# A change to a kernel

A Trainium2 kernel in raw Bass. Each change is traced through the code before it is run; then its result is given, and at the end why.

## The inputs

From the reference program:

~~~python
D_MODEL = 1024
BATCH = 1
SEQ = 512
DEPTH = 1
N_META = 16
ATT_HEADS = 4
ATT_HEAD_DIM = 64
ATT_V_DIM = 2 * ATT_HEAD_DIM
REC_HEADS = 4
REC_DK = 128
REC_DV = 128
ATT_WIDTH = ATT_HEADS * ATT_V_DIM
REC_WIDTH = REC_HEADS * REC_DV
MIX_WIDTH = ATT_WIDTH + REC_WIDTH
COL_SIZES = (
    ATT_HEADS * 2 * ATT_HEAD_DIM,
    ATT_HEADS * 2 * ATT_HEAD_DIM,
    ATT_WIDTH,
    REC_HEADS * REC_DK,
    REC_HEADS * REC_DK,
    REC_WIDTH,
    REC_WIDTH,
)
IN_COLS = sum(COL_SIZES)
SPLIT_POINTS = tuple(int(v) for v in np.cumsum(COL_SIZES)[:-1])
Q_BLOCK = 128
REC_CHUNK = 64
ROPE_THETA = 10000.0
PEER_HEADS = 8
PEER_QUERY_DIM = 256
N_KEYS = 128
N_EXPERTS = N_KEYS * N_KEYS
PEER_TOPK = 16
PEER_BLOCK = 128
EPS = 1e-6
DEPTH_2 = 4
N_MIXERS = 3
EXPAND = 2
D_INNER = EXPAND * D_MODEL
POOL_WINDOWS = (2, 4, 8, 16)
N_POOL_GROUPS = len(POOL_WINDOWS)
POOL_GROUP = D_INNER // N_POOL_GROUPS
CONV_WIDTH = 3
N_HEADS = 16
QK_NOPE_DIM = 128
QK_ROPE_DIM = 64
Q_LORA_RANK = 384
def setup_inputs(seed=0):
    out = dict(first_inputs(seed))
    for name, value in second_inputs(seed + 1).items():
        if name != "x":
            out[name + "_2"] = value
    return out
def setup_inputs(seed=0):
    import zlib
    import numpy as np
    out = dict(_drawn_inputs(seed))
    spreads = {}
    factors = {'diff_lambda_k2': 4.173,
     'pool_norm_2': 2.777,
     'pool_scale_2': 3.941,
     'conv_norm_2': 2.79,
     'mla_norm_2': 8.0,
     'mla_q_norm_2': 8.0,
     'mla_kv_norm_2': 8.0,
     'final_norm_2': 2.795}
    for name, (base, spread) in spreads.items():
        noise = np.random.default_rng([zlib.crc32(name.encode()), seed]).standard_normal(out[name].shape)
        drawn = base * np.exp(spread * noise) if base else spread * noise
        out[name] = __import__('jax').numpy.asarray(drawn.astype(out[name].dtype))
    for name, factor in factors.items():
        out[name] = (out[name] * factor).astype(out[name].dtype)
    return out
~~~

## The kernel

This version passes the check below. Parts that the changes do not touch are left out, as marked.

~~~python
import math
from contextlib import ExitStack
import numpy as np
import concourse.bass as bass
from concourse import mybir
F32 = mybir.dt.float32
F32R = mybir.dt.float32r
BF16 = mybir.dt.bfloat16
PARTS = 3
BATCH = 8
I32 = mybir.dt.int32
U32 = mybir.dt.uint32
# ... lines 13 to 15 left out
P = 128
D = 1024
KD = D // P
T = 512
TT = T // P
M = 16
TM = T + M
EPS = 1e-6
BIG_NEG = -1e30
HEADS = 4
LAM_INIT = 0.8 - 0.6 * math.exp(-0.3 * 0)
GLA_LEVELS = 7
# ... lines 28 to 32 left out
KI = DI // P
WINDOWS = (2, 4, 8, 16)
MLA_HEADS = 16
QL, KL = 3, 2
# ... lines 37 to 55 left out
SLAB_AT, N_FIRST = _starts(_FIRST, 0)
# ... lines 57 to 76 left out
TILE_AT, N_TILES = _starts(
    (("ak", 4), ("aq", 4), ("rf", 4), ("av", 5), ("rq", 4), ("ri", 5), ("rg", 4), ("wo", 8), ("wq", 16), ("sk", 16),
     ("hid", KEYS), ("pin0", 32), ("pgrp0", 16), ("pout0", 8), ("cin", 64), ("cout", 8),
     ("mlat", 6), ("mz", 16), ("mqr", 8), ("mhead", 48), ("mout", 8),
     ("pin1", 32), ("pgrp1", 16), ("pout1", 8)), 0)
# ... lines 82 to 98 left out
def _weight_places(tile):
# ... lines 100 to 102 left out
    first = (QL + KL) * i + (QL if x == "k" else 0)
# ... lines 104 to 112 left out
HEAD_SLABS, HEAD_SLAB_LAST = _head_slabs()
def _high_at_step():
    step_of = {j: step for step, tiles in HEAD_TILES_AT.items() for j in tiles}
    out, step = {}, 0
    for x in range(RING, len(HEAD_SLABS) + RING):
        step = max(step + 1 if x > RING else 0, step_of.get(HEAD_SLAB_LAST[x - RING], -1) + 1)
# ... lines 119 to 126 left out
    for step, products in at_step.items():
# ... lines 128 to 136 left out
        s0, t0 = SLAB_AT[name], TILE_AT[name]
# ... lines 138 to 155 left out
    for i in range(KEYS):
        need[U_AT + i] = TILE_AT["hid"] + i + 1
    return need
FREED = _freed()
# ... lines 160 to 166 stand in the diff
STREAMED = ("ffn", "pool0", "conv", "mla", "pool1", "fin2")
AHEAD_OF_NORM = ("mix", "ffn", "pool0", "conv", "mla", "pool1")
RAW_AT, _ = _starts([(name, KD) for name in AHEAD_OF_NORM], 0)
RAW_TILES = dict(mix=4, ffn=6, pool0=4, conv=4, mla=6, pool1=4)
SCALED_AT, _ = _starts([(name, RAW_TILES[name]) for name in AHEAD_OF_NORM], 0)
FIRST_OF = dict(mix="ak", ffn="wq", pool0="pin0", conv="cin", mla="mlat", pool1="pin1")
SPLIT_AT, _ = _starts([(name, n) for name, n in NORMS if name in ("mix", "ffn", "pool0", "conv", "mla", "qlat", "kvlat", "pool1")], 0)
PAR_AT, N_PAR = _starts(
    (("mix", 8), ("ffn", 8), ("fin1", 8), ("pool0", 8), ("pool1", 8), ("conv", 8), ("mla", 8), ("fin2", 8),
# ... lines 176 to 187 left out
        self.eng, self.sem, self.n, self.i, self.per = eng, sem, 0, None, 0
# ... lines 189 to 192 left out
    def wait(self, n=None):
        self.eng.wait_ge(self.sem, at(self.n if n is None else n, self.i, self.per))
# ... lines 195 to 200 left out
def build(nc, a):
    with ExitStack() as ctx:
        psA = ctx.enter_context(nc.psum_tensor("ring_banks", [P, 4, 512], F32))
        psB = ctx.enter_context(nc.psum_tensor("work_banks", [P, 4, 512], F32))
        psBf = psB[:, :, :].rearrange("p b n -> p (b n)")
        top = [0]
        base = (nc.sbuf_base + 255) // 256 * 256
        place = {}
        def region(name, *shape, dtype=F32):
            size = int(np.prod(shape))
            if size >= T and size % 64 == 0:
                top[0] = (top[0] + 63) // 64 * 64
            place[name] = top[0]
            top[0] += (size + 7) // 8 * 8
            assert top[0] <= COLUMNS, (name, top[0])
            return nc.alloc_sbuf_tensor_at(name, [P, *shape], dtype, offset=base + 4 * place[name])[:]
# ... lines 217 to 220 left out
        def sem(name):
            return ctx.enter_context(nc.semaphore(name))
        hT = region("hT", KD, T)
        xn = region("xn", KD, T)
# ... lines 225 to 233 left out
        sq = region("sq", 2, TM)
# ... lines 235 to 238 left out
        ones = region("ones", P)
        const = region("const", N_CONST)
        par = region("par", N_PAR)
        ident = const[:, 0:P]
# ... lines 243 to 245 left out
        def pcol(name, i=0, n=1):
            c = PAR_AT[name] + i
            return par[:, c:c + n]
# ... lines 249 to 251 left out
        def over(name, column, *shape):
            return nc.alloc_sbuf_tensor_at(name, [P, *shape], F32, offset=base + 4 * column)[:]
# ... lines 254 to 260 left out
        gate = region("gate", HEADS, T)
# ... lines 262 to 265 left out
        mixed = raw[:, 0:KD * T].rearrange("p (k t) -> p k t", k=KD)
# ... lines 267 to 270 left out
        qd, kd = lev[0], over("kd", place["ms"], HEADS, TM)
        lb = region("lb", 4, 4)
        el = region("el", HEADS, TT + 1)
        lamc = region("lamc", 8)
# ... lines 275 to 281 left out
        av = region("av", TT + 1, T)
        probs = region("probs", 2, TM)
        lgm = over("levels", place["ropt"], GLA_LEVELS + 1, P)
        wgt = region("wgt", TM)
        wT = region("wT", TT + 1, P)
        smax = region("smax", 2)
        nmax = region("nmax", 2)
        ssum = region("ssum", 2)
        rsum = region("rsum", 2)
# ... lines 291 to 298 stand in the diff
        it_, jt_, gt_ = region("slot_row", T), region("slot_column", T), region("slot_gate", T)
        peer = top[0]
        stage = [region(f"stage{b}", KEYS // 4, 4, STAGE) for b in range(2)]
        ones_at = top[0]
# ... lines 303 to 312 left out
        top[0] = ones_at
        vhi = [region("vhi0", 4, D, dtype=F32R)]
        top[0] = peer
# ... lines 316 to 331 left out
        top[0] = expert
# ... lines 333 to 340 left out
        top[0] = stay
# ... lines 342 to 350 left out
        top[0] = stay
# ... lines 352 to 356 left out
        top[0] = stay
# ... lines 358 to 392 left out
        raw_x = dict(
            mix=raw_parts("mix", (mix_raw, 2 * KD)),
            ffn=raw_parts("ffn", (place["lev0"], 2 * KD)),
            pool0=raw_parts("pool0", (place["vhi0"], KD), (place["gbuf"], 4), (place["ge"], 4)),
            conv=raw_parts("conv", (place["y_lo"], KD), (place["y_hi"], KD)),
            mla=raw_parts("mla", (place["cbuf"], 2 * KD)),
            pool1=raw_parts("pool1", (place["pooled_hi"] + 2 * T, KD), (place["zb"] + 2 * T, KD)))
# ... lines 400 to 421 left out
        m_h = sem("mixed_split")
# ... lines 423 to 426 left out
        done = sem("tile_computed")
        out_ = sem("tile_taken")
        sqr = sem("square_ready")
        squ = sem("square_summed")
        tot = sem("streamed_squares_summed")
        msr = sem("mean_square_ready")
        rtr = sem("root_ready")
        xnr = sem("normed_ready")
# ... lines 435 to 446 left out
        a_p = sem("att_probs")
        a_w = sem("att_weights")
        a_t = sem("att_weights_transposed")
# ... lines 450 to 456 stand in the diff
        g_kd = sem("gla_k_difference")
        g_x = sem("gla_decays_ready")
        g_qs = sem("q_activated")
        g_gs = sem("gate_activated")
        g_l = sem("gla_level_ready")
        g_a = sem("gla_pairs")
        g_c = sem("gla_pairs_copied")
        g_t = sem("gla_k_transposed")
        g_k = sem("gla_k_copied")
        g_u = sem("gla_update")
        g_s = sem("gla_state")
        g_q = sem("gla_k_and_q_ready")
        g_z = sem("gla_pairs_zeroed")
        g_o = sem("gla_out")
        g_oc = sem("gla_out_copied")
# ... lines 472 to 506 left out
        s_out = sem("output_written")
        block = ctx.enter_context(nc.Block())
        def slab(s):
# ... lines 510 to 517 stand in the diff
            return s + 1 - 2 * (s > SLAB_AT["sk"])
        def slab_in(eng, s, i=None, per=RING):
            eng.wait_ge(split_v_ if s in VECTOR_SLABS else split, at(LOW_N[s], i, per))
        @block.sync
        def _(sp):
            def load_slab(src, s, j, i=None):
                if s >= RING:
                    step = 0 if i is None else FREED[s] - FREED[s - RING]
                    sp.wait_ge(done, at(FREED[s - RING], i, step))
                piece = src[j] if i is None else src[bass.ds(i * RING + j, 1)].rearrange("o p n -> p (o n)")
                sp.dma_start(slot[s % RING], piece.rearrange("p (k m) -> p k m", k=8)).then_inc(loaded[s % RING], 16)
            def layer(name, n, first=True):
# ... lines 530 to 536 left out
                if name == "mout":
                    for x in range(RING, n):
                        last, k = OUT_ORDER[8 * (x - RING) + 7]
                        if k == 15:
                            sp.wait_ge(done, TILE_AT["mout"] + last + 1)
# ... lines 542 to 563 left out
            for name, n in _FIRST[1:]:
                layer(name, n)
                if name == "aq":
                    sp.wait_ge(done, TILE_AT["ak"] + 4)
# ... lines 568 to 636 left out
            for name, n in _SECOND:
                layer(name, n, first=name != "pin0")
                if name == "mlat":
                    sp.wait_ge(done, TILE_AT["cout"] + 8)
                    sp.dma_start(posi.bitcast(I32), a["positions"]).then_inc(s_tab2, 16)
            for k in range(KD):
                sp.wait_ge(xnr, NORM_AT["fin2"] + k + 1)
                sp.dma_start(a["out"][:, k, :], xn[:, k, :]).then_inc(s_out, 16)
            sp.wait_ge(s_out, 16 * KD)
        @block.gpsimd
        def _(pool):
            pool.memset(ones, 1.0).then_inc(s_ones, 1)
# ... lines 649 to 669 left out
            pool.tensor_tensor(kd, kd, kk, ALU.mult).then_inc(g_q, 1)
            pool.wait_ge(g_x, 3)
            pool.tensor_tensor(qd, qd, q_rec, ALU.mult).then_inc(g_q, 1)
# ... lines 673 to 684 left out
        def _(pe):
            def norm(name, meta=False):
                n, k0, kn = NORM_I[name], NORM_AT[name], NORM_K[name]
                if n:
                    pe.wait_ge(msr, NORM_I["fin1"] if name == "pool0" else n)
                if name in STREAMED:
                    pe.wait_ge(squ, k0 + kn)
                    if name == "pool0":
                        pe.wait_ge(p_ya, KD)
                        pe.matmul(psB[:, 2, :], ones, ms[:, 0:T], start=True, stop=True)
                    pe.matmul(psB[:, 3, :], ones, newt[:, 0:T], start=True, stop=True).then_inc(tot, 1)
                    return
                for k in range(kn):
                    pe.wait_ge(sqr, k0 + k + 1)
                    if meta:
# ... lines 700 to 713 stand in the diff
                return psA[:, t % RING, :]
            def first_tiles(name):
                s0, t0 = SLAB_AT[FIRST_OF[name]], TILE_AT[FIRST_OF[name]]
                for r in range(RAW_TILES[name]):
                    slab_in(pe, s0 + r)
                    if name == "pool0":
                        pe.wait_ge(p_ya, (t0 + r) % RING + 1)
                    bank = free_bank(t0 + r)
# ... lines 722 to 725 left out
                    mm.then_inc(done, 1)
# ... lines 727 to 730 left out
            def first_tiles_of_all():
# ... lines 732 to 736 left out
                for k in range(8):
# ... lines 738 to 742 left out
                    if k == 7:
                        mm.then_inc(done, 1)
# ... lines 745 to 747 left out
                    pe.wait_ge(sqr, k + 1)
                    pe.matmul(psB[:, 3, :], ones, sq[:, k % 2, 0:T], start=k == 0, stop=k == 7).then_inc(squ, 1)
                for r in range(1, 4):
                    slab_in(pe, s0 + r)
                    for k in range(8):
                        if k == 7:
                            pe.wait_ge(msr, 1)
                            meta_of(r)
                        mm = product(pe, psA[:, r, :], pick(slab(s0 + r), k), raw_x["mix"](k), k == 0, k == 7)
                    mm.then_inc(done, 1)
            def project8(name, n, x=(xh, xlo), meta=False, between=None, fresh=None, done_tiles=0):
                s0, t0 = SLAB_AT[name], TILE_AT[name]
                def tiles(r0, count, i, first=0):
# ... lines 761 to 763 left out
                    for k in range(8):
                        if fresh and r0 == max(done_tiles - 4, 0) and i is None:
                            pe.wait_ge(fresh[0], fresh[1] + k + 1)
                        for r in range(r0, r0 + count):
# ... lines 768 to 773 left out
                            if k == 7:
                                mm.then_inc(done, 1)
# ... lines 776 to 788 left out
                first = 4 if fresh or between else 0
# ... lines 790 to 793 left out
            def project16(name, x, ready, base=0):
                s0, t0 = SLAB_AT[name], TILE_AT[name]
                with pe.Fori(0, 2) as i:
                    for r in range(4):
                        bank = free_bank(t0 + r, i, 4)
# ... lines 799 to 806 left out
            def tokens_first(name, meta_bank, between):
                s0, t0 = SLAB_AT[name], TILE_AT[name]
                for r in range(4):
                    between(r)
                    slab_in(pe, s0 + r)
                    for t in range(TT + 1):
                        if r == 0 and t < TT:
                            free_bank(t0 + t)
                        bank = psA[:, (t0 + t) % RING, :] if t < TT else psB[0:M, meta_bank, :]
# ... lines 816 to 844 left out
            def filler(name, r):
                s0, t = SLAB_AT[name], TILE_AT[name] + r
                pe.wait_ge(out_, t)
                bank = psA[:, 0, :]
                if name == "ri":
                    for k in range(8):
                        if r == 0 and k % 2 == 0:
                            slab_in(pe, s0 + k // 2)
                        w = tuple(v.rearrange("p k m -> p (k m)")[:, k % 2 * 512:k % 2 * 512 + 512] for v in slab(s0 + k // 2))
                        if r < TT:
                            mm = product(pe, bank, pick((xh, xlo), k, slice(r * P, r * P + P)), w, k == 0, k == 7)
                        else:
                            mm = product(pe, bank[0:M, :], pick((xmh, xmlo), k), w, k == 0, k == 7)
                else:
                    slab_in(pe, s0 + r)
                    for k in range(8):
                        mm = product(pe, bank, pick(slab(s0 + r), k), pick((xh, xlo), k, slice(0, T)), k == 0, k == 7)
                mm.then_inc(done, 1)
            def scores(n):
                h, i = divmod(n, TT)
                keys = M + (i + 1) * P
# ... lines 866 to 881 left out
            def turn(n):
# ... lines 883 to 888 left out
                pe.transpose(meta_turned(i), wgt[:, 0:M], ident).then_inc(a_t, 1)
            def weigh(n):
                h, i = divmod(n, TT)
                pe.wait_ge(a_c, n + 1)
                if i == 0 and h:
                    pe.wait_ge(a_oc, h)
# ... lines 895 to 897 left out
                pe.matmul(o, av[0:M, TT, h * P:(h + 1) * P], wT[0:M, TT, :], start=False, stop=True).then_inc(a_o, 1)
            def level(lv, heads):
                if lv < GLA_LEVELS:
                    pe.wait_ge(g_l, lv + 1)
                for h in heads:
                    if HEADS * lv + h >= 2:
                        pe.wait_ge(g_c, HEADS * lv + h - 1)
                    for c in range(TT):
                        if lv < GLA_LEVELS:
                            left = right = lev[lv % 2][:, h, c * P:(c + 1) * P]
                        else:
# ... lines 909 to 914 stand in the diff
                if n in FILL:
                    filler(*FILL[n])
                if 0 <= lv <= GLA_LEVELS:
                    level(lv, (0, 1))
# ... lines 919 to 941 stand in the diff
                        left, right = kdT[0:M, h, TT, :], ri[0:M, TT, h * P:(h + 1) * P]
                    else:
# ... lines 944 to 950 stand in the diff
                for c in range(TT):
                    o = psA[:, h, c * P:(c + 1) * P]
# ... lines 953 to 967 stand in the diff
                    mm = product(pe, psA[:, (t0 + r) % RING, :], pick(slab(s0 + r), k), pick((xh, mixed_lo), k), False, k == 7)
                mm.then_inc(done, 1)
            for r in range(4, 8):
                slab_in(pe, s0 + r)
                bank = free_bank(t0 + r)
                for k in range(8):
                    mm = product(pe, bank, pick(slab(s0 + r), k), pick((xh, mixed_lo), k), k == 0, k == 7)
                mm.then_inc(done, 1)
            first_tiles("ffn")
# ... lines 977 to 981 left out
            for tt in range(TT):
                for b in range(4):
                    bank = free_bank(t0 + 4 * tt + b)
# ... lines 985 to 988 left out
                    mm.then_inc(done, 1)
            def ahead_tile(u, i=None, per=4):
                t = TILE_AT["hid"] + u
                slab_in(pe, U_AT + u, i, per)
                bank = free_bank(t, i, per)
                for k in range(8):
                    mm = product(pe, bank, pick(slab(U_AT + u), k), pick((xh, xlo), k, slice(0, T)), k == 0, k == 7)
                mm.then_inc(done, 1)
            for tt in range(TT):
# ... lines 998 to 1008 left out
                pe.transpose(b[:, 2 * P:3 * P], gates.rearrange("p h k -> p (h k)"), ident).then_inc(p_tp, 1)
# ... lines 1010 to 1059 left out
            def pool_layer(j):
# ... lines 1061 to 1065 left out
                with pe.Fori(0, 2) as i:
                    for r in range(4):
                        slab_in(pe, s0 + r, i)
                        for half in range(2):
                            t = 2 * r + half
                            bank = free_bank(t0 + t, i, 8)
# ... lines 1072 to 1078 left out
            first_tiles("conv")
            project8("cin", 64, fresh=(xnr, NORM_AT["conv"]), done_tiles=4)
            project16("cout", (yh, yb), c_y)
            first_tiles("mla")
# ... lines 1083 to 1094 left out
            for t in range(8):
                bank = free_bank(t0 + t)
# ... lines 1097 to 1104 left out
            def head_tile(j):
                ln, (x, i) = (lat_hi, lat_lo), HEAD_TILES[j]
                bank = psA[:, j % 2, :]
# ... lines 1108 to 1119 left out
            def mla_scores(s):
                p, n = divmod(s, TT)
                keys, here = (n + 1) * P, slice(n * P, (n + 1) * P)
# ... lines 1123 to 1203 left out
        def _(act):
            def slab_high(s, i=None, per=RING):
                act.wait_ge(loaded[s % RING], at(16 * (s // RING + 1), i, 16 * per // RING))
                act.activation(whi[s % RING], slot[s % RING], ACT.Copy).then_inc(whr, 1)
            def lat_squares(name, first):
                act.wait_ge(out_, TILE_AT["mlat"] + first + NORM_K[name])
                for k in range(NORM_K[name]):
                    x = NORM_AT[name] + k
                    act.wait_ge(squ, x - 1)
                    act.activation(sq[:, x % 2, 0:T], lat[:, first + k, :], ACT.Square).then_inc(sqr, 1)
            def root_of(name):
                act.wait_ge(msr, NORM_I[name] + 1)
                w = TM if name == "mix" else T
                act.activation(rt[:, 0:w], ms[:, 0:w], ACT.Abs_reciprocal_sqrt).then_inc(rtr, 1)
            def norm(name, ready=None, during=(), behind=(), takes=None, ahead=()):
                k0, kn = NORM_AT[name], NORM_K[name]
                for k in range(kn):
                    if k0 + k >= 2:
                        act.wait_ge(squ, k0 + k - 1)
# ... lines 1223 to 1226 left out
                    act.activation(sq[:, (k0 + k) % 2, 0:T], hT[:, k, :], ACT.Square).then_inc(sqr, 1)
                    for s in during[k] if during else ():
                        slab_high(s)
                if name == "mix":
                    act.wait_ge(s_meta, 16)
                    act.activation(meta_sq, hM, ACT.Square).then_inc(xm_q, 1)
# ... lines 1233 to 1237 left out
                def high(k):
                    act.wait_ge(xsc, SPLIT_AT[name] + k + 1)
                    act.activation(xh[:, k, :], xn[:, k, :], ACT.Copy).then_inc(xhi, 1)
                if takes:
# ... lines 1242 to 1257 left out
                    slab_high(s + 3)
                    for x in range(4, RAW_TILES[name]):
                        if name == "mla" and x == 4:
                            lat_squares("qlat", 0)
                        takes(x)
                        slab_high(s + x)
# ... lines 1264 to 1277 stand in the diff
            def take(dst, t, i=None, per=0, func=ACT.Copy, rows=P, bank=None):
                act.wait_ge(done, at(t + 1, i, per))
                act.activation(dst, psA[0:rows, t % RING if bank is None else bank, :], func).then_inc(out_, 1)
            def take_key(r):
                act.wait_ge(scl, SCALED_AT["mix"] + r + 1)
                act.activation(kraw[:, r, 0:M], psB[:, r, 0:M], ACT.Copy)
                take_scaled("mix", kraw[:, r, M:TM], r)
            slab_high(0)
# ... lines 1286 to 1288 left out
            act.activation(lamc[:, 6:8], lamc[:, 0:2], ACT.Sigmoid, scale=-1.0).then_inc(s_lame, 1)
# ... lines 1290 to 1294 left out
            for r in range(4):
                act.wait_ge(done, TILE_AT["rf"] + r + 1)
# ... lines 1297 to 1303 left out
            act.wait_ge(done, TILE_AT["av"] + TT + 1)
            for t in range(TT):
                act.activation(av[:, t, :], psA[:, (TILE_AT["av"] + t) % RING, :], ACT.Copy).then_inc(out_, 1)
            act.activation(av[0:M, TT, :], psB[0:M, 3, :], ACT.Copy).then_inc(out_, 1)
            slab_high(SLAB_AT["rq"] + 3)
            def exps(n):
                i = n % TT
                keys = M + (i + 1) * P
# ... lines 1312 to 1314 left out
                for p in range(2):
                    at0 = 2 * T * p
                    mm = act.activation(probs[:, p, 0:keys], psBf[:, at0:at0 + keys], ACT.Exp,
                                        bias=nmax[:, p:p + 1], scale=0.125, accum_out=ssum[:, p:p + 1])
                mm.then_inc(a_p, 1)
            def take_filler(name, r):
                t = TILE_AT[name] + r
                if name == "ri":
# ... lines 1323 to 1328 stand in the diff
                if n in FILL:
                    take_filler(*FILL[n])
                act.wait_ge(a_t, n + 1)
                if n:
                    act.wait_ge(a_o, n)
                act.activation(wT[:, 0:i + 1, :], psB[:, 3, 0:(i + 1) * P].rearrange("p (a b) -> p a b", b=P), ACT.Copy)
                act.activation(wT[0:M, TT, :], meta_turned(i), ACT.Copy).then_inc(a_c, 1)
                lv = n - FIRST_LEVEL + 1
                if 0 <= lv < GLA_LEVELS:
                    act.wait_ge(g_d, lv + 1)
# ... lines 1339 to 1344 stand in the diff
                if n in FILL:
                    name, r = FILL[n]
                    if name == "rq":
                        slab_high(SLAB_AT["ri"] + r)
                    elif (name, r) == ("ri", TT):
                        for x in range(RING):
                            slab_high(SLAB_AT["rg"] + x)
                    elif name == "rg":
                        slab_high(SLAB_AT["wo"] + r)
# ... lines 1354 to 1356 left out
                if n == FIRST_LEVEL + GLA_LEVELS + 1:
                    act.wait_ge(g_kd, 1)
                    act.activation(kd, kd, ACT.Exp).then_inc(g_x, 1)
                if n == FIRST_LEVEL + GLA_LEVELS + 2:
# ... lines 1361 to 1388 stand in the diff
                 takes=lambda r: take_scaled("ffn", qp[:, r, :], r))
            for r in (6, 7):
                take(qp[:, r, :], TILE_AT["wq"] + r)
                slab_high(wq + 4 + r)
            with act.Fori(0, 1) as i:
                for r in range(4):
                    take(qp[:, bass.ds(i * 4 + (8 + r), 1), :].rearrange("p o n -> p (o n)"), TILE_AT["wq"] + 8 + r, i, 4)
                    slab_high(wq + 12 + r, i)
# ... lines 1397 to 1477 left out
            def pool_layer(j):
                s0 = SLAB_AT[f"pin{j}"]
                t0 = TILE_AT[f"pin{j}"]
                def first(r):
# ... lines 1482 to 1558 left out
            def mla_exp(s):
                keys, x = (s % TT + 1) * P, s % 2
# ... lines 1561 to 1597 left out
        def _(dve):
# ... lines 1599 to 1603 left out
            def newton(name, dst, w=T):
                dve.wait_ge(rtr, NORM_I[name] + 1)
# ... lines 1606 to 1611 left out
            def scale_first(name, r):
                t = TILE_AT[FIRST_OF[name]] + r
                dve.wait_ge(done, t + 1)
                if name == "mix":
                    dve.tensor_tensor(psB[:, r, 0:M], psB[:, r, 0:M], rstd[:, T:TM], ALU.mult)
                dve.tensor_tensor(psA[:, t % RING, :], psA[:, t % RING, :], rstd[:, 0:T], ALU.mult).then_inc(scl, 1)
            def norm(name, src, dst, g, meta=False, width=D):
                k0, kn = NORM_AT[name], NORM_K[name]
                if name in STREAMED:
                    dve.wait_ge(tot, STREAMED.index(name) + 1)
                else:
                    dve.wait_ge(squ, k0 + kn)
# ... lines 1624 to 1627 left out
                dve.tensor_scalar(ms[:, 0:T], psB[:, 3, :], 1.0 / width, EPS, ALU.mult, ALU.add).then_inc(msr, 1)
                if name == "pool0":
# ... lines 1630 to 1634 left out
                    dve.tensor_scalar(ms[:, 0:T], ms[:, 0:T], EPS, None, ALU.add).then_inc(msr, 1)
# ... lines 1636 to 1639 left out
                if NORM_I[name]:
                    dve.wait_ge(xnr, k0)
                wide = name in SPLIT_AT
                def lo(k):
# ... lines 1644 to 1646 left out
                    dve.tensor_tensor(low, full, high.bitcast(F32), ALU.subtract).then_inc(xnr, 1)
                for k in range(kn):
# ... lines 1649 to 1651 left out
                    dve.scalar_tensor_tensor(dst(k), src(k), g(k), rstd[:, 0:T], ALU.mult, ALU.mult).then_inc(xsc if wide else xnr, 1)
# ... lines 1653 to 1658 left out
                if meta:
                    for k in range(kn):
                        ins = dve.scalar_tensor_tensor(xm[:, k, :], hM[:, k, :], g(k), rstd[:, T:TM], ALU.mult, ALU.mult)
                    ins.then_inc(xm_s, 1)
# ... lines 1663 to 1683 stand in the diff
            def raw_split(name, k):
                high, low = raw_x[name](k)
                g = wfg[:, k:k + 1] if name == "pool0" else pcol(name, k)
                step(dve.tensor_scalar(high, hT[:, k, :], g, None, ALU.mult))
                step.wait()
                dve.scalar_tensor_tensor(low, hT[:, k, :], g, high.bitcast(F32), ALU.mult, ALU.subtract).then_inc(rawr, 1)
            def add_square(name, k):
                x = NORM_AT[name] + k
                dve.wait_ge(sqr, x + 1)
                dve.wait_ge(squ, x)
# ... lines 1694 to 1701 left out
                ins.then_inc(squ, 1)
            def add_tiles(name, then, upto=0):
                s0, t0 = SLAB_AT[name], TILE_AT[name]
                for k in range(KD):
                    dve.wait_ge(done, t0 + k + 1)
                    dve.tensor_tensor(hT[:, k, :], hT[:, k, :], psA[:, (t0 + k) % RING, :], ALU.add).then_inc(out_, 1)
# ... lines 1708 to 1722 left out
                step(dve.tensor_scalar(xm[:, k, :], hM[:, k, :], pcol("mix", k), None, ALU.mult))
# ... lines 1724 to 1729 left out
            step(dve.tensor_tensor(wfg, pcol("fin1", 0, KD), pcol("pool0", 0, KD), ALU.mult))
            step(dve.tensor_tensor(wfwf, pcol("fin1", 0, KD), pcol("fin1", 0, KD), ALU.mult))
# ... lines 1732 to 1737 left out
            dve.tensor_reduce(lamc[:, 0:2], lamp, AX_X, ALU.add).then_inc(s_lam, 1)
            step(dve.tensor_tensor(lb[:, 2, :], pcol("lb0", 0, 4), pcol("lb1", 0, 4), ALU.subtract))
            dve.tensor_tensor(lb[:, 3, :], pcol("lb1", 0, 4), pcol("lb0", 0, 4), ALU.subtract).then_inc(s_lam, 1)
# ... lines 1741 to 1746 left out
            step(dve.tensor_scalar(lamc[:, 5:6], pcol("att"), 1.0 - LAM_INIT, None, ALU.mult))
# ... lines 1748 to 1771 left out
            def maxima(n):
                i = n % TT
                keys = M + (i + 1) * P
# ... lines 1775 to 1781 left out
            def weights(n):
                keys = M + (n % TT + 1) * P
# ... lines 1784 to 1796 left out
            def sums():
# ... lines 1798 to 1800 left out
                dve.tensor_tensor_scan(cflat, reset, cflat, 0.0, ALU.mult, ALU.add).then_inc(g_cs, 1)
# ... lines 1802 to 1823 left out
            def pairs_of(lv, heads):
                mask = lgm[:, lv, :].bitcast(U32).unsqueeze(1).to_broadcast([P, TT, P])
                for h in heads:
                    dve.wait_ge(g_a, HEADS * lv + h + 1)
                    if lv:
                        dve.wait_ge(g_c, HEADS * (lv - 1) + h + 1)
                    dve.copy_predicated(pairT[:, h, :].rearrange("p (c t) -> p c t", t=P), mask,
                                        psA[:, 1 + h % 2, :].rearrange("p (c t) -> p c t", t=P)).then_inc(g_c, 1)
            maxima(0)
            for n in range(HEADS * TT):
# ... lines 1834 to 1845 left out
                if lv == GLA_LEVELS + 1:
# ... lines 1847 to 1849 left out
                if lv == -1:
                    dve.wait_ge(g_qs, 1)
                if -1 <= lv < GLA_LEVELS - 1:
# ... lines 1853 to 1860 stand in the diff
            for n in range(1, TT):
                dve.wait_ge(g_u, n + 1)
                dve.wait_ge(g_s, n)
                for h in range(HEADS):
                    ins = dve.scalar_tensor_tensor(state[:, n, h, :], state[:, n - 1, h, :], el[:, h, n - 1:n],
                                                   psB[:, n, h * P:(h + 1) * P], ALU.mult, ALU.add)
                ins.then_inc(g_s, 1)
            def split_mixed(x):
# ... lines 1869 to 1883 stand in the diff
            norm_stream("ffn")
            siu = si.bitcast(U32)
            pos = posu.bitcast(U32)
            ab = abu.bitcast(U32)
            def best16(rows):
                first, cut, second = [], [], []
                for row, rest, best, where in rows:
                    first.append(step(dve.max(best[:, 0:8], row)))
                for x, (row, rest, best, where) in enumerate(rows):
                    step.wait(first[x])
# ... lines 1894 to 2008 left out
            for d in range(KD):
                dve.wait_ge(p_yd, d + 1)
                bank = psA[:, d, :] if d < 4 else psB[:, d - 4, :]
# ... lines 2012 to 2052 left out
                        step(dve.scalar_tensor_tensor(hT[:, k, :], hT[:, k, :], pcol("fin1", k), first_rstd, ALU.mult, ALU.mult))
# ... lines 2054 to 2082 left out
                add_tiles(f"pout{j}", "fin2" if j else "conv", s0 + 16)
# ... lines 2084 to 2171 left out
            def mla_max(s):
                keys, x = (s % TT + 1) * P, s % 2
# ... lines 2174 to 2177 left out
            def mla_weights(s):
                keys, x = (s % TT + 1) * P, s % 2
# ... lines 2180 to 2245 left out
def _layout(x):
# ... lines 2247 to 2263 left out
    conv = [_slabs(np.stack([c[1], c[2], c[0], c[3]], axis=1).reshape(4 * KI, P, KD, P)),
# ... lines 2265 to 2273 left out
    heads = [parts[x] for x in HEAD_SLABS]
    wo = _tiles(x["mla_w_out_2"][0])
    mla = [_slabs(_tiles(np.concatenate([w[:, 0:640], kr, kr], axis=1))), _slabs(_tiles(w[:, 704:])),
# ... lines 2277 to 2303 left out
~~~

## The check

Each version is built for the chip and then run in the instruction-level simulator with its race detector on. The run must end, and the outputs must be finite and agree with the reference within bounds. A version can fail by a data race, a semaphore race, a deadlock, NaN or inf, wrong values, a read of memory that it has not written, or a refusal by the build. The simulator fills memory that was never written with NaN and refuses most reads of bytes that still belong to an earlier tile.

## Change 1, to the kernel above

~~~diff
--- before.py
+++ after.py
@@ -160,7 +160,8 @@
 FILL = {0: ("rq", 0), 1: ("rq", 1), 2: ("rq", 2), 3: ("rq", 3), 4: ("ri", 0), 6: ("ri", 1), 8: ("ri", 2), 10: ("ri", 3),
         11: ("ri", 4), 13: ("rg", 0), 14: ("rg", 1), 15: ("rg", 2)}
 FIRST_LEVEL = 5
-NORMS = (("mix", 8), ("att", HEADS), ("rec", HEADS), ("ffn", 8), ("fin1", 0), ("pool0", 8), ("conv", 8), ("mla", 8), ("qlat", 3), ("kvlat", 2), ("pool1", 8), ("fin2", 8))
+G_COPIES = HEADS * (GLA_LEVELS + 1)
+NORMS = (("mix", 8), ("ffn", 8), ("fin1", 0), ("pool0", 8), ("conv", 8), ("mla", 8), ("qlat", 3), ("kvlat", 2), ("pool1", 8), ("fin2", 8))
 NORM_I = {name: i for i, (name, _) in enumerate(NORMS)}
 NORM_K = dict(NORMS)
 NORM_AT, _ = _starts(NORMS, 0)
@@ -291,8 +292,10 @@
         top[0] = shared
         state = region("state", TT, HEADS, P)
         kdT = region("kdT", HEADS, TT + 1, P)
-        head_ms, head_root = region("head_ms", HEADS * T), region("head_root", HEADS * T)
-        head_rstd = over("head_rstd", place["xn"] + HEADS * T, HEADS * T)
+        late_sq = region("late_squares", 2, T)
+        head_ms, head_root, head_factor = [region(f"head_{x}", HEADS, TT) for x in ("mean", "root", "factor")]
+        assert top[0] <= place["av"]
+        head_sq = [sq[:, 0, 0:T], sq[:, 1, 0:T], late_sq[:, 0, :], late_sq[:, 1, :]]
         top[0] = stay
         early = [region(f"early{b}", T) for b in range(4)]
         expert = top[0]
@@ -450,7 +453,13 @@
         a_c = sem("att_weights_copied")
         a_o = sem("att_out")
         a_oc = sem("att_out_copied")
-        n_m = sem("mixed_ready")
+        n_m = sem("gated_recurrence_ready")
+        h_sq = sem("head_squared")
+        h_su = sem("head_squares_summed")
+        h_ms = sem("head_mean_square_ready")
+        h_rt = sem("head_root_ready")
+        h_f = sem("head_factor_ready")
+        h_sp = sem("head_factor_spread")
         g_cs = sem("gla_sums")
         g_d = sem("gla_difference")
         g_e = sem("gla_exp")
@@ -510,8 +519,6 @@
             return whi[s % RING], wlo[s % RING]
         def meta_turned(i):
             return psB[0:M, 3, T - P:T] if i < TT - 1 else psB[0:M, 1, P:2 * P]
-        def meta_keys(h):
-            return psA[0:M, 3, 0:P] if h % 2 == 0 else psB[0:M, 3, 0:P]
         def pick(parts, *index):
             return tuple(p[(slice(None),) + index] for p in parts)
         def slab_n(s):
@@ -700,14 +707,18 @@
                         pe.matmul(psB[:, 2, 0:M], ones, sq[:, (k0 + k) % 2, T:TM], start=(k == 0), stop=(k == kn - 1))
                     pe.matmul(psB[:, 3, :], ones, sq[:, (k0 + k) % 2, 0:T],
                               start=(k == 0), stop=(k == kn - 1)).then_inc(squ, 1)
-            def norm_heads(name, keys=False):
-                pe.wait_ge(msr, NORM_I[name])
+            def sum_heads(first, bank):
                 for h in range(HEADS):
-                    k = NORM_AT[name] + h
-                    if keys and h == HEADS - 1:
-                        pe.wait_ge(g_k, HEADS)
-                    pe.wait_ge(sqr, k + 1)
-                    pe.matmul(psB[:, h, :], ones, sq[:, k % 2, 0:T], start=True, stop=True).then_inc(squ, 1)
+                    pe.wait_ge(h_sq, first + h + 1)
+                    for c in range(TT):
+                        x = h * TT + c
+                        mm = pe.matmul(psB[:, bank, x:x + 1], head_sq[h][:, c * P:(c + 1) * P], ones[:, 0:1], start=True, stop=True)
+                mm.then_inc(h_su, 1)
+            def spread_factor(h, bank):
+                for c in range(TT):
+                    factor = head_factor[:, h, c:c + 1].to_broadcast([P, P])
+                    mm = pe.matmul(psB[:, bank, c * P:(c + 1) * P], factor, ident, start=True, stop=True)
+                mm.then_inc(h_sp, 1)
             def free_bank(t, i=None, per=0):
                 if t >= RING:
                     pe.wait_ge(out_, at(t - RING + 1, i, per))
@@ -909,6 +920,12 @@
                             left, right = kk[:, h, c * P:(c + 1) * P], q_rec[:, h, c * P:(c + 1) * P]
                         mm = pe.matmul(psA[:, 1 + h % 2, c * P:(c + 1) * P], left, right, start=True, stop=True)
                     mm.then_inc(g_a, 1)
+            def turn_keys(h):
+                if h >= 2:
+                    pe.wait_ge(g_k, h - 1)
+                for c in range(TT):
+                    mm = pe.transpose(psA[:, 1 + h % 2, c * P:(c + 1) * P], kd[:, h, c * P:(c + 1) * P], ident)
+                mm.then_inc(g_t, 1)
             scores(0)
             for n in range(HEADS * TT):
                 lv = n - FIRST_LEVEL
@@ -919,23 +936,22 @@
                 turn(n)
                 if n + 1 < HEADS * TT:
                     scores(n + 1)
+                else:
+                    turn_keys(2)
+                    turn_keys(3)
+                    for h in range(HEADS):
+                        mm = pe.transpose(psB[0:M, 0, h * P:(h + 1) * P], kd[:, h, T:TM], ident)
+                    mm.then_inc(g_t, 1)
                 weigh(n)
                 if 0 <= lv <= GLA_LEVELS:
                     level(lv, (2, 3))
-            pe.wait_ge(g_c, HEADS * (GLA_LEVELS + 1))
-            pe.wait_ge(g_q, 1)
-            pe.wait_ge(a_oc, HEADS)
-            for h in range(HEADS):
-                if h >= 2:
-                    pe.wait_ge(g_k, h - 1)
-                for c in range(TT):
-                    pe.transpose(psA[:, 1 + h % 2, c * P:(c + 1) * P], kd[:, h, c * P:(c + 1) * P], ident)
-                pe.transpose(meta_keys(h), kd[:, h, T:TM], ident).then_inc(g_t, 1)
-                if h == 1:
-                    filler("rg", 3)
-            norm_heads("att", keys=True)
-            pe.wait_ge(g_k, HEADS)
-            pe.wait_ge(msr, NORM_I["att"] + 1)
+                if n == HEADS * TT - 2:
+                    pe.wait_ge(g_c, G_COPIES)
+                    pe.wait_ge(g_q, 1)
+                    turn_keys(0)
+                    turn_keys(1)
+            filler("rg", 3)
+            pe.wait_ge(g_k, HEADS + 1)
             for n in range(TT):
                 for h in range(HEADS):
                     if n == 0:
@@ -944,7 +960,10 @@
                         left, right = kdT[:, h, n - 1, :], ri[:, n - 1, h * P:(h + 1) * P]
                     mm = pe.matmul(psB[:, n, h * P:(h + 1) * P], left, right, start=True, stop=True)
                 mm.then_inc(g_u, 1)
+            pe.wait_ge(g_s, 1)
+            sum_heads(0, 0)
             pe.wait_ge(out_, TILE_AT["rg"] + 4)
+            pe.wait_ge(a_oc, HEADS)
             pe.wait_ge(g_s, TT)
             pe.wait_ge(g_q, 2)
             for h in range(HEADS):
@@ -953,15 +972,30 @@
                     pe.matmul(o, ri[:, c, h * P:(h + 1) * P], pairT[:, h, c * P:(c + 1) * P], start=True, stop=False)
                     mm = pe.matmul(o, state[:, c, h, :], qd[:, h, c * P:(c + 1) * P], start=False, stop=True)
                 mm.then_inc(g_o, 1)
-            norm_heads("rec")
-            pe.wait_ge(g_oc, HEADS)
             s0, t0 = SLAB_AT["wo"], TILE_AT["wo"]
-            for r in range(4):
-                slab_in(pe, s0 + r)
-            for k in range(HEADS):
+            def attention_half(k):
                 pe.wait_ge(m_h, k + 1)
                 for r in range(4):
                     product(pe, psA[:, (t0 + r) % RING, :], pick(slab(s0 + r), k), pick((xh, mixed_lo), k), k == 0, False)
+            pe.wait_ge(h_f, 1)
+            for h in range(HEADS - 1):
+                spread_factor(h, h + 1)
+            pe.wait_ge(h_ms, 1)
+            sum_heads(HEADS, 0)
+            pe.wait_ge(m_h, 1)
+            spread_factor(HEADS - 1, 1)
+            for r in range(4):
+                slab_in(pe, s0 + r)
+            pe.wait_ge(n_m, HEADS)
+            attention_half(0)
+            attention_half(1)
+            pe.wait_ge(h_f, 2)
+            pe.wait_ge(h_ms, 2)
+            for h in range(HEADS):
+                pe.wait_ge(m_h, (2, 3, 3, 4)[h])
+                spread_factor(h, (h + 2) % TT)
+            attention_half(2)
+            attention_half(3)
             for r in range(4):
                 for k in range(HEADS, 8):
                     pe.wait_ge(m_h, k + 1)
@@ -1264,14 +1298,9 @@
                 if name == "mix":
                     act.wait_ge(xm_s, 1)
                     act.activation(xmh, xm[:, 0:KD, :], ACT.Copy).then_inc(xm_h, 1)
-            def squares(name, first, heads=range(HEADS)):
-                for h in heads:
-                    k = NORM_AT[name] + h
-                    act.wait_ge(squ, k - 1)
-                    act.activation(sq[:, k % 2, 0:T], mixed[:, first + h, :], ACT.Square).then_inc(sqr, 1)
-            def root(name):
-                act.wait_ge(msr, NORM_I[name] + 1)
-                act.activation(head_root, head_ms, ACT.Abs_reciprocal_sqrt).then_inc(rtr, 1)
+            def head_root_of(n):
+                act.wait_ge(h_ms, n)
+                act.activation(head_root, head_ms, ACT.Abs_reciprocal_sqrt).then_inc(h_rt, 1)
             def take_scaled(name, dst, r, func=ACT.Copy):
                 act.wait_ge(scl, SCALED_AT[name] + r + 1)
                 act.activation(dst, psA[:, (TILE_AT[FIRST_OF[name]] + r) % RING, :], func).then_inc(out_, 1)
@@ -1323,6 +1352,9 @@
                     take(ri[:, r, :] if r < TT else ri[0:M, TT, :], t, rows=P if r < TT else M, bank=0)
                 else:
                     take((q_rec if name == "rq" else gate)[:, r, :], t, bank=0)
+            def take_keys(h):
+                act.wait_ge(g_t, h + 1)
+                act.activation(kdT[:, h, 0:TT, :], psA[:, 1 + h % 2, :].rearrange("p (a b) -> p a b", b=P), ACT.Copy).then_inc(g_k, 1)
             exps(0)
             for n in range(HEADS * TT):
                 h, i = divmod(n, TT)
@@ -1339,6 +1371,11 @@
                     act.activation(lev[lv % 2], lev[lv % 2], ACT.Exp).then_inc(g_e, 1)
                 if n + 1 < HEADS * TT:
                     exps(n + 1)
+                else:
+                    take_keys(2)
+                    take_keys(3)
+                    act.wait_ge(g_t, HEADS + 1)
+                    act.activation(kdT[0:M, :, TT, :], psB[0:M, 0, :].rearrange("p (h b) -> p h b", b=P), ACT.Copy).then_inc(g_k, 1)
                 if i == TT - 1:
                     act.wait_ge(a_o, n + 1)
                     act.activation(mixed[:, h, :], psA[:, 3, :], ACT.Copy).then_inc(a_oc, 1)
@@ -1361,28 +1398,24 @@
                     act.activation(el[:, :, 0:TT], cum[:, :, P - 1:T:P], ACT.Exp).then_inc(g_x, 1)
                     act.wait_ge(g_c, HEADS * GLA_LEVELS)
                     act.activation(qd, cum[:, :, 0:T], ACT.Exp).then_inc(g_x, 1)
-            def take_keys(h):
-                act.wait_ge(g_t, h + 1)
-                act.activation(kdT[:, h, 0:TT, :], psA[:, 1 + h % 2, :].rearrange("p (a b) -> p a b", b=P), ACT.Copy)
-                act.activation(kdT[0:M, h, TT, :], meta_keys(h), ACT.Copy).then_inc(g_k, 1)
-            take_keys(0)
-            take_keys(1)
-            act.wait_ge(a_oc, HEADS)
-            squares("att", 0, (0, 1))
+                    take_keys(0)
+                    take_keys(1)
+                    act.wait_ge(g_c, G_COPIES)
+                    act.wait_ge(a_oc, HEADS - 1)
+                    for x in range(HEADS - 1):
+                        act.activation(head_sq[x], mixed[:, x, :], ACT.Square).then_inc(h_sq, 1)
+                if n == HEADS * TT - 1:
+                    act.activation(head_sq[h], psA[:, 3, :], ACT.Square).then_inc(h_sq, 1)
             take_filler("rg", 3)
-            take_keys(2)
-            take_keys(3)
-            squares("att", 0, (2, 3))
-            root("att")
-            slab_high(SLAB_AT["wo"] + 3)
             act.wait_ge(out_, TILE_AT["rg"] + 4)
             act.activation(gate, gate, ACT.Silu).then_inc(g_gs, 1)
+            head_root_of(1)
+            slab_high(SLAB_AT["wo"] + 3)
+            act.wait_ge(h_su, 1)
             for h in range(HEADS):
                 act.wait_ge(g_o, h + 1)
-                act.activation(mixed[:, HEADS + h, :], psA[:, h, :], ACT.Copy).then_inc(g_oc, 1)
-            act.wait_ge(g_oc, HEADS)
-            squares("rec", HEADS)
-            root("rec")
+                act.activation(head_sq[h], psA[:, h, :], ACT.Square).then_inc(h_sq, 1)
+            head_root_of(2)
             wo, wq = SLAB_AT["wo"], SLAB_AT["wq"]
             norm("ffn", ready=(out_, TILE_AT["wo"]),
                  during=[(wo + 4 + k,) for k in range(6)] + [(), ()], behind=(wq + 2, wq + 3),
@@ -1663,21 +1696,16 @@
                     dve.wait_ge(xm_h, 1)
                     dve.wait_ge(xm_s, 1)
                     dve.tensor_tensor(xmlo, xm[:, 0:KD, :], xmh.bitcast(F32), ALU.subtract).then_inc(xm_l, 1)
-            def norm_heads(name, first, g):
-                mean, root, r = head_ms, head_root, head_rstd
-                k0 = NORM_AT[name]
-                dve.wait_ge(squ, k0 + HEADS)
-                dve.tensor_scalar(mean, psBf, 1.0 / P, EPS, ALU.mult, ALU.add).then_inc(msr, 1)
-                dve.wait_ge(rtr, NORM_I[name] + 1)
-                step(dve.scalar_tensor_tensor(r, root, -0.5, root, ALU.mult, ALU.mult))
-                step.wait()
-                step(dve.tensor_tensor(r, r, mean, ALU.mult))
-                step.wait()
-                step(dve.scalar_tensor_tensor(r, r, 1.5, root, ALU.add, ALU.mult))
-                step.wait()
-                for h in range(HEADS):
-                    m = mixed[:, first + h, :]
-                    dve.scalar_tensor_tensor(m, m, g(h), r[:, h * T:(h + 1) * T], ALU.mult, ALU.mult).then_inc(xnr, 1)
+            def factor_of_heads(n, bank):
+                dve.wait_ge(h_su, n)
+                sums_of = psB[:, bank, 0:HEADS * TT].rearrange("p (h c) -> p h c", c=TT)
+                dve.tensor_scalar(head_ms, sums_of, 1.0 / P, EPS, ALU.mult, ALU.add).then_inc(h_ms, 1)
+                dve.wait_ge(h_rt, n)
+                step(dve.scalar_tensor_tensor(head_factor, head_root, -0.5, head_root, ALU.mult, ALU.mult))
+                step.wait()
+                step(dve.tensor_tensor(head_factor, head_factor, head_ms, ALU.mult))
+                step.wait()
+                dve.scalar_tensor_tensor(head_factor, head_factor, 1.5, head_root, ALU.add, ALU.mult).then_inc(h_f, 1)
             def norm_stream(name):
                 norm(name, lambda k: hT[:, k, :], lambda k: xn[:, k, 0:T],
                      lambda k: wfg[:, k:k + 1] if name == "pool0" else pcol(name, k))
@@ -1853,8 +1881,6 @@
                     decayed(lv + 1)
                 if 0 <= lv <= GLA_LEVELS:
                     pairs_of(lv, (2, 3))
-            dve.wait_ge(done, TILE_AT["rg"] + 4)
-            norm_heads("att", 0, lambda h: lamc[:, 5:6])
             dve.wait_ge(g_x, 2)
             dve.wait_ge(g_u, 1)
             dve.tensor_copy(state[:, 0].rearrange("p h v -> p (h v)"), psB[:, 0, :]).then_inc(g_s, 1)
@@ -1869,15 +1895,26 @@
                 step(dve.tensor_copy(xh[:, x, 0:T], mixed[:, x, :]))
                 step.wait()
                 dve.tensor_tensor(mixed_lo[:, x, :], mixed[:, x, :], xh[:, x, 0:T].bitcast(F32), ALU.subtract).then_inc(m_h, 1)
+            factor_of_heads(1, 0)
+            dve.wait_ge(g_gs, 1)
             for h in range(HEADS):
-                dve.wait_ge(xnr, NORM_AT["att"] + h + 1)
+                dve.wait_ge(h_sq, HEADS + h + 1)
+                dve.scalar_tensor_tensor(mixed[:, HEADS + h, :], psA[:, h, :], pcol("rec", h), gate[:, h, :],
+                                         ALU.mult, ALU.mult).then_inc(n_m, 1)
+            dve.wait_ge(done, TILE_AT["rg"] + 4)
+            for h in range(HEADS):
+                dve.wait_ge(h_sp, h + 1)
+                m = mixed[:, h, :]
+                step(dve.scalar_tensor_tensor(m, m, lamc[:, 5:6], psB[:, h + 1 if h < HEADS - 1 else 1, :], ALU.mult, ALU.mult))
+                step.wait()
                 split_mixed(h)
-            dve.wait_ge(g_gs, 1)
-            norm_heads("rec", HEADS, lambda h: pcol("rec", h))
+            factor_of_heads(2, 0)
             for h in range(HEADS):
-                dve.wait_ge(xnr, NORM_AT["rec"] + h + 1)
-                dve.tensor_tensor(mixed[:, HEADS + h, :], mixed[:, HEADS + h, :], gate[:, h, :], ALU.mult).then_inc(n_m, 1)
                 dve.wait_ge(n_m, h + 1)
+                dve.wait_ge(h_sp, HEADS + h + 1)
+                m = mixed[:, HEADS + h, :]
+                step(dve.tensor_tensor(m, m, psB[:, (h + 2) % TT, :], ALU.mult))
+                step.wait()
                 split_mixed(HEADS + h)
             add_tiles("wo", "ffn")
             dve.wait_ge(out_, TILE_AT["wo"] + 8)
~~~

### Trace

1. Hunks in order.
 - Adds `G_COPIES` = 4*8 = 32. Drops "att" and "rec" from `NORMS`, so `NORM_I` and `NORM_AT` shift by 2 and 8.
 - Shared area: `head_ms`, `head_root` and `head_factor` become [4,4]; `late_sq` is [2,512]; `head_sq` is built from `sq` and `late_sq`; `head_rstd` goes.
 - Semaphores: `h_sq`, `h_su`, `h_ms`, `h_rt`, `h_f`, `h_sp` are new. `meta_keys` goes.
 - PE: `sum_heads`, `spread_factor` and `turn_keys` are new. Key transposes move to n=14 and n=15, meta keys go to psB bank 0, and the `wo` order changes.
 - ACT: `take_keys` and the attention squares move into the loop; `head_root_of` is new.
 - DVE: `factor_of_heads`, a fused recurrence gate, and factors read from psB.

2. Do the shared norm counts still match? Formerly att and rec each raised `msr` and `rtr` once and `squ`, `sqr` and `xnr` four times. All those increments are gone. `NORM_I["ffn"]` is 1 and `NORM_AT["ffn"]` is 8, which is what "mix" leaves. `NORM_I["fin1"]` is 2, matching mix plus ffn for the pool0 wait. The shift of 8 keeps the `% 2` parity of `sq`. `SPLIT_AT` never included att or rec. The counts agree. Unprinted lines that might name the removed keys cannot be judged.

3. Key transposes at n=14. PE has issued `scores(15)` and `weigh(14)`, then waits `g_c` 32 and `g_q` 1. Level 7 runs at n=12, so the 32 copies need nothing later. `g_q` 1 needs the kd Exp, which ACT issues at n=13. `turn_keys(0)` and `turn_keys(1)` write psA banks 1 and 2, whose last readers were those `copy_predicated` reads. ACT reaches `take_keys(0)` in its n=14 block, after `exps(15)`; PE needs nothing from beyond that point. No cycle.

4. n=15. `turn_keys(2)` waits `g_k` 1 and `turn_keys(3)` waits `g_k` 2, both given at ACT's n=14. Meta transposes write psB[0:16, 0, :]. Are scores(15) still being read there? Keys = 528, so scores use banks 0/1 and 2/3. `turn(15)` consumes the weights, which come after both the Exp reads and the maxima that fed the bias, so bank 0 is free. ACT concurrently copies banks 3 and 1 only. `g_t` becomes 5 and ACT waits `HEADS + 1`; `g_k` becomes 5 and PE waits `HEADS + 1`. `weigh(15)` needs `a_c` 16, which ACT gives before its else branch. That closes both slot reuse and order.

5. Is kdT written too early over attention data? The first kdT write follows `g_t` 1, behind `scores(15)` in PE order; the Trainium skill's TensorE page states that matmuls complete in program order. Q and K operands are therefore finished. `av`, still needed by `weigh(15)`, is excluded by `assert top[0] <= place["av"]`. State 2048, kdT 2560, late squares 1024 and the three 16-column tensors come to 5680 columns. The allocations between `shared` and `av` are left out, so their exact contents cannot be checked. `late_sq` begins where the old `head_ms` did.

6. Squares. At n=14 ACT waits `g_c` 32 and `a_oc` 3 (its own increments at n=3, 7, 11), then squares heads 0 to 2. Head 3 is squared from psA bank 3 after `a_o` 16. That Square comes after `a_oc` 4, so could PE overwrite bank 3 on `a_oc` alone? `sum_heads(0, 0)` waits `h_sq` 4 before the recurrence output, so no. Does sq[0] or sq[1] overlap kd, whose meta columns are read at n=15? kd starts at `ms` and is contiguous. The allocation of ms is left out, so where sq lies relative to kd is a guess, but the old version wrote both sq halves while heads 2 and 3 were unturned. No new overlap appears.

7. `sum_heads`: out[:, x] = square[128 dims, 128 tokens].T @ ones[:, 0:1], giving token sums in column h*4+c, which matches "(h c)". Every column uses start=True and none accumulates further, so clearing written bits over the bank destroys no data. Bank 0 held update 0, and `g_s` 1 says it was copied. DVE then reads one PSUM input of 16 columns.

8. `factor_of_heads`: root = ms^-1/2; the three operations give root*(1.5 - 0.5*root²*ms), with step waits between. `head_ms` is ordered back through `h_rt`. For round 2, DVE rewrites `head_factor` after `h_sp` 4, hence after all PE reads. ACT rewrites `head_root` after `h_ms` 2, which follows `h_sp` waits that imply `h_f` 1. Closed.

9. `spread_factor`: a stationary operand with step 0 and `ident` moving give out[m, n] = factor[n], placed per c. Partition comes from dim 0 and the step lies in the free dimension, so the form is legal on the pages' operand rules. fp32 output is [128,128] within one bank.

10. psB rotation. Attention factors: h=0,1,2 to banks 1,2,3 after `g_s` 4, and h=3 to bank 1 after `m_h` 1. DVE reads `h + 1 if h < HEADS - 1 else 1`: 1,2,3,1, which agrees. Recurrence factors: banks 2,3,0,1 with waits `m_h` 2,3,3,4. The previous readers are heads 1, 2, the round-2 mean (`h_ms` 2) and head 3, so each wait covers its reader. `(h + 2) % TT` matches on DVE.

11. Deadlock across engines. ACT's root(1) needs `h_ms` 1, which needs `h_su` 1 and `h_sq` 4, all earlier. ACT then squares psA banks after `h_su` 1 and `g_o`; PE `sum_heads(4, 0)` waits `h_sq` 5..8 and `h_ms` 1. DVE waits `h_sq` 5..8, giving `n_m` 4 without any spread beyond those PE has issued. DVE h=0 uses `h_sp` 1 and gives `m_h` 1, which releases the fourth spread. `attention_half(0)` and `attention_half(1)` need `m_h` 2. DVE finishes head 3, then factor 2 with `h_su` 2 and `h_rt` 2. PE spreads 5..8 and closes with `m_h` 8. No cycle. The `whr` order is unchanged: `wo + 3` still follows `wo + 2`.

12. psA. The new DVE product reads bank h after ACT's square of bank h, so there is no bank collision. PE starts `wo` into these banks after `n_m` 4. Spreads between attention halves write psB, leaving the open psA groups' bits alone. `gate` is covered by `g_gs` 1. xh is overwritten only after `done` of rg 3. The rec value is o*weight*gate*factor, the same product reordered, and the squares are taken from unscaled o.

13. sq in the ffn norm: `squ` >= 7 is already met and protects nothing. Yet ACT has passed `head_root_of(2)`, whose `h_ms` 2 follows `h_su` 2, the end of PE's reads. Closed by that line.

14. No fault was found. The riskiest new accesses are the kdT and late-square writes while attention head 3 is unfinished, closed by `act.wait_ge(g_t, h + 1)` behind `scores(15)` and by the assert on `av`. The residual risk lies in unseen overlays and unseen references to the removed norms. The forecast is a pass.

Verdict before the run: it passes the check (chance of passing: 80 in 100).

### Result

The version passed the check. It also gave the right result on a Trainium2 chip.

## Why change 1 passed

A near version failed with a data race:

~~~text
PsumBankConflict: PSUM bank conflict (core 0): Activation READ(ring_banks) and the earlier DVE READ(ring_banks) both use PSUM bank 0, partitions 0-31, and nothing orders them: the earlier instruction is DVE instruction #285 and engine Activation is only synchronized with DVE instructions through #281.
[cut]
~~~

From that version to this one:

~~~diff
--- before.py
+++ after.py
@@ -1899,5 +1899,5 @@
             dve.wait_ge(g_gs, 1)
             for h in range(HEADS):
-                dve.wait_ge(g_o, h + 1)
+                dve.wait_ge(h_sq, HEADS + h + 1)
                 dve.scalar_tensor_tensor(mixed[:, HEADS + h, :], psA[:, h, :], pcol("rec", h), gate[:, h, :],
                                          ALU.mult, ALU.mult).then_inc(n_m, 1)
~~~

The place most easily broken is the shared read of the recurrence output in `psA`. ACT squares bank `h` with `act.activation(head_sq[h], psA[:, h, :], ACT.Square).then_inc(h_sq, 1)`, and DVE multiplies the same bank by its weight and gate. PE's `g_o` releases ACT, and alone would release both.

The line that keeps them apart is `dve.wait_ge(h_sq, HEADS + h + 1)`. Four increments of `h_sq` come from the attention squares, so the waits are for 5, 6, 7 and 8: DVE reads bank `h` only after ACT's square of that bank has completed. ACT may then be on bank `h + 1`, a different bank.

The near version had `dve.wait_ge(g_o, h + 1)` there. That orders DVE behind PE but not against ACT. Its message names an Activation READ and a DVE READ of `ring_banks` bank 0 with nothing ordering them. The message gives no source lines, but the wait is the only line that differs, and only `h = 0` reads bank 0 there, so that is the pair for `h = 0`. The numbers fit: ACT last waited on DVE for `h_ms`, and the product for `h = 0` is the fourth DVE compute instruction after the one that raises it, as #285 is after #281.

The deciding rule is in the message and on the PSUM skill page: two different engines may not access one bank and quadrant at once, two reads included. The page reports a hardware error and mostly wrong data for colliding readers. No chip run of the near version is shown.

PE reuses these banks only after `pe.wait_ge(n_m, HEADS)`, which follows both readers.

The trace in hindsight. The forecast was right. Step 12 decided it: DVE's product reads bank h after ACT's square, "so there is no bank collision". Step 11 had supplied the wait, `h_sq` 5..8, but step 12 did not quote it, and step 14 named the kdT and late-square writes as the riskiest access instead. 

Step 6 rested partly on a guess about where `sq` lies relative to `kd`. Steps 2 and 5 left open the unprinted uses of the removed norm names and the regions between `shared` and `av`. Step 4 relied on the unprinted body of `weights`. The pass and the right result on the chip settle those doubts for this version.

To carry over. When a change makes a second engine read a PSUM bank and quadrant directly that another engine also reads, check that one reader is ordered after the other's completion, for instance by a wait on its completion semaphore. A wait by both on the producing matmul does not order them.
